# A change to a kernel

A Trainium2 kernel in Tile. Each change is traced through the code before it is run; then its result is given, and at the end why.

## The inputs

From the reference program:

~~~python
D_MODEL = 1024
BATCH = 1
SEQ = 256
DEPTH = 2
N_A_LAYERS = DEPTH // 2
N_B_LAYERS = DEPTH - N_A_LAYERS
A_CHUNK = 128
A_GROUPS = 8
A_WIDTH = 2 * D_MODEL
A_GROUP_DIM = A_WIDTH // A_GROUPS
B_HEADS = 16
B_HEAD_DIM = D_MODEL // B_HEADS
B_BLOCK = 256
B_TOPK = 3
B_QCHUNK = 32
N_EXPERTS = 64
TOP_K = 8
N_GROUPS = 8
TOPK_GROUPS = 4
EXPERT_DIM = 256
SHARED_DIM = 256
ROUTED_SCALE = 2.5
MOE_ROW_BLOCK = 128
RMS_EPS = 1e-6
LN_EPS = 1e-5
NEG_INF = -1e30
kernel_name = 'hybrid_gmlp_moba_moe_yoco'
_drawn_inputs = setup_inputs
def setup_inputs(seed: int = 0) -> dict:
    key = jax.random.key(seed)
    ks = jax.random.split(key, 32)
    f32 = jnp.float32
    def nrm(k, shape, s):
        return jax.random.normal(k, shape, f32) * s
    D = D_MODEL
    return {
        'x': nrm(ks[0], (BATCH, SEQ, D), 1.0),
        'c': nrm(ks[1], (BATCH, D), 1.0),
        'ada_w': nrm(ks[2], (DEPTH, D, 6 * D), 0.2 * D ** -0.5),
        'ada_b': nrm(ks[3], (DEPTH, 6 * D), 0.02),
        'norm_mix': 1.0 + nrm(ks[4], (DEPTH, D), 0.02),
        'norm_ffn': 1.0 + nrm(ks[5], (DEPTH, D), 0.02),
        'a_w_in': nrm(ks[6], (N_A_LAYERS, D, 2 * A_WIDTH), D ** -0.5),
        'a_b_in': nrm(ks[7], (N_A_LAYERS, 2 * A_WIDTH), 0.02),
        'a_ln_g': 1.0 + nrm(ks[8], (N_A_LAYERS, A_WIDTH), 0.02),
        'a_ln_b': nrm(ks[9], (N_A_LAYERS, A_WIDTH), 0.02),
        'a_w_s': nrm(ks[10], (N_A_LAYERS, A_GROUPS, A_CHUNK, A_CHUNK), 0.5 * A_CHUNK ** -0.5),
        'a_b_s': 1.0 + nrm(ks[11], (N_A_LAYERS, A_GROUPS, A_CHUNK), 0.02),
        'a_w_out': nrm(ks[12], (N_A_LAYERS, A_WIDTH, D), A_WIDTH ** -0.5),
        'kv_norm': 1.0 + nrm(ks[13], (D,), 0.02),
        'kv_ada_w': nrm(ks[14], (D, 2 * D), 0.2 * D ** -0.5),
        'kv_ada_b': nrm(ks[15], (2 * D,), 0.02),
        'kv_w_k': nrm(ks[16], (D, D), D ** -0.5),
        'kv_w_v': nrm(ks[17], (D, D), D ** -0.5),
        'b_w_q': nrm(ks[18], (N_B_LAYERS, D, D), D ** -0.5),
        'b_w_o': nrm(ks[19], (N_B_LAYERS, D, D), D ** -0.5),
        'moe_router': nrm(ks[20], (DEPTH, D, N_EXPERTS), D ** -0.5),
        'moe_bias': nrm(ks[21], (DEPTH, N_EXPERTS), 0.01),
        'moe_w_gate': nrm(ks[22], (DEPTH, N_EXPERTS, D, EXPERT_DIM), D ** -0.5),
        'moe_w_up': nrm(ks[23], (DEPTH, N_EXPERTS, D, EXPERT_DIM), D ** -0.5),
        'moe_w_down': nrm(ks[24], (DEPTH, N_EXPERTS, EXPERT_DIM, D), EXPERT_DIM ** -0.5),
        'sh_w_gate': nrm(ks[25], (DEPTH, D, SHARED_DIM), D ** -0.5),
        'sh_w_up': nrm(ks[26], (DEPTH, D, SHARED_DIM), D ** -0.5),
        'sh_w_down': nrm(ks[27], (DEPTH, SHARED_DIM, D), SHARED_DIM ** -0.5),
        'final_norm': 1.0 + nrm(ks[28], (D,), 0.02),
    }
def setup_inputs(seed=0):
    import zlib
    import numpy as np
    out = dict(_drawn_inputs(seed))
    spreads = {}
    factors = {'norm_mix': 8.0,
     'norm_ffn': 3.374,
     'a_b_in': 8.0,
     'a_ln_g': 8.0,
     'a_ln_b': 8.0,
     'a_b_s': 8.0,
     'kv_norm': 8.0,
     'kv_ada_w': 3.145,
     'kv_ada_b': 8.0,
     'final_norm': 2.739}
    for name, (base, spread) in spreads.items():
        noise = np.random.default_rng([zlib.crc32(name.encode()), seed]).standard_normal(out[name].shape)
        drawn = base * np.exp(spread * noise) if base else spread * noise
        out[name] = __import__('jax').numpy.asarray(drawn.astype(out[name].dtype))
    for name, factor in factors.items():
        out[name] = (out[name] * factor).astype(out[name].dtype)
    return out
~~~

## The kernel

This version passes the check below. Parts that the changes do not touch are left out, as marked.

~~~python
from contextlib import ExitStack, nullcontext
import concourse.bass as bass
import concourse.tile as tile
from concourse import mybir
from concourse.bass import ds
from concourse._compat import with_exitstack
F32 = mybir.dt.float32
F32R = mybir.dt.float32r
BF16 = mybir.dt.bfloat16
I32 = mybir.dt.int32
AF = mybir.ActivationFunctionType
ALU = mybir.AluOpType
AX = mybir.AxisListType
P = 128
D = 1024
KT = 8
NE = 64
NJ = 96
RMS_EPS = 1e-6
# ... lines 20 to 25 stand in the diff
    n = NE - s0
    dyn = [160, 128, 128, 128] + [96] * 7 + [64] * 18
    dyn += [32] * (n - len(dyn))
    caps += dyn[:n]
    odd = [k for k in range(s0, NE) if caps[k] % 64]
    items = [[k] for k in range(s0, NE) if caps[k] % 64 == 0]
    first = [list(range(a, min(a + 2, s0))) for a in range(0, s0, 2)]
    for p in first:
        if len(p) == 1 and caps[p[0]] % 64:
# ... lines 35 to 38 left out
    items.sort(key=cost)
# ... lines 40 to 50 left out
    for k in seq:
        c = caps[k]
        base = 0
# ... lines 54 to 64 left out
    for blk in blocks:
        if len(blk) == 1:
            k, base, _ = blk[0]
            units += [(k, base), (k, base + 32)]
        else:
            for s in blk:
                units.append((s[0], s[1]) if s else (NE + 1, 0))
    while len(units) % 8:
# ... lines 73 to 78 stand in the diff
    import numpy as np
    cols = []
    at = 0
    def add(name, a):
        nonlocal at
        a = np.broadcast_to(np.asarray(a, np.float32), (P, np.shape(a)[-1]))
        _TAB[name] = (at, a.shape[1])
        at += a.shape[1]
        cols.append(a)
    p = np.arange(P)[:, None]
    add("iota", np.arange(P)[None, :])
# ... lines 90 to 96 stand in the diff
        ub = np.array([u[1] for u in units])
        nb = len(units) // 2
        s = np.arange(P) % 64
        idx = np.stack([ub[2 * b + s // 32] + s % 32 + 1 for b in range(nb)], axis=1)
        add(f"idx{l}", idx)
        e = np.arange(NE)
        key = np.where(e < STATIC[l], (NE - e) * 32768, NE - 1 - e)
        add(f"key{l}", key[None, :])
        add(f"kcol{l}", np.concatenate([key, key])[:, None])
        add(f"caps{l}", np.array(caps)[None, :])
# ... lines 107 to 114 left out
def tile_model(ctx: ExitStack, tc: tile.TileContext, A: dict, out: bass.AP):
    nc = tc.nc
    V, S, G, T = nc.vector, nc.scalar, nc.gpsimd, nc.tensor
    cst = ctx.enter_context(tc.tile_pool(name="cst", bufs=1))
    wp = ctx.enter_context(tc.tile_pool(name="wp", bufs=1))
    big = ctx.enter_context(tc.tile_pool(name="big", bufs=5))
    sb = ctx.enter_context(tc.tile_pool(name="sb", bufs=1))
    ps = ctx.enter_context(tc.tile_pool(name="ps", bufs=4, space=bass.MemoryType.PSUM))
    uid = [0]
    def nm(s):
        uid[0] += 1
        return f"{s}_{uid[0]}"
    def b8(shape=(P, KT, 256), dt=F32):
        return big.tile(list(shape), dt, tag="b8", name=nm("b8"))
    def s2(shape, dt=F32):
        return sb.tile(list(shape), dt, tag="s2", name=nm("s2"), bufs=6)
    def h1(shape, dt=F32):
        return sb.tile(list(shape), dt, tag="h1", name=nm("h1"), bufs=5)
    def sm(shape, dt=F32, tag="sm", bufs=5):
        return sb.tile(list(shape), dt, tag=tag, name=nm(tag), bufs=bufs)
    def g4(shape, dt=F32):
        return sb.tile(list(shape), dt, tag="g4", name=nm("g4"), bufs=2)
    def wk(shape=(P, 512), dt=F32):
        return ps.tile(list(shape), dt, tag="wk", name=nm("wk"), bufs=4)
    def accs():
        return [ps.tile([P, 512], F32, tag="acc", name=nm("acc"), bufs=4) for _ in range(4)]
    issued = []
    def after(back=1):
        return tc.issue_after(issued[-back]) if len(issued) >= back else nullcontext()
    def load_w(src, n=6144, xa=None, xb=None):
        wa = wb = None
        with after():
            if n >= 4096:
                wa = (xa or wp).tile([P, 4096], F32, tag="wa", name=nm("wa"), bufs=2 if xa else 3)
                ins = nc.sync.dma_start(wa, src[:, 0:4096])
            if n % 4096:
                wb = (xb or wp).tile([P, 2048], F32, tag="wb", name=nm("wb"), bufs=1 if xb else 3)
                ins = nc.sync.dma_start(wb, src[:, n - 2048:n])
        issued.append(ins.ins)
        return wa, wb
    def load_cols(src, i, n, k=KT):
        wa, wb = load_w(src[:, i * 6144:i * 6144 + n], n)
        if wa is not None:
            wa = wa.rearrange("p (k n) -> p k n", k=k)
        if wb is not None:
# ... lines 160 to 176 stand in the diff
    tab = cst.tile([P, NTAB], F32, name="tab")
    def tb(name, rows=P):
        a, n = _TAB[name]
        return tab[0:rows, a:a + n]
# ... lines 181 to 184 left out
    G.memset(onesf, 1.0)
    ident = cst.tile([P, P], F32, name="ident")
# ... lines 187 to 189 left out
    onesb = cst.tile([P, P], BF16, name="onesb")
# ... lines 191 to 194 left out
    G.affine_select(tri, onesb, [[1, P]], ALU.is_ge, 0.0, base=0, channel_multiplier=-1)
# ... lines 196 to 200 left out
    G.iota(pidxb, [[0, 1]], base=0, channel_multiplier=1, allow_small_or_imprecise_dtypes=True)
    cs = cst.tile([P, KT], F32, name="cs")
    S.activation(cs, pkc("c"), AF.Silu)
    def ada_block(wsrc, biasT, i, dstT, nt=3, gate=None, quiet=False):
        wa, wb = load_w(wsrc, 6144 if nt == 3 else 4096)
        wav = wa.rearrange("p (k n) -> p k n", k=KT)
        sa = s2((P, 512))
        if not quiet:
            V.tensor_scalar(wav[:, 0, :], wav[:, 0, :], cs[:, 0:1], None, ALU.mult)
            for k in range(1, KT):
                V.scalar_tensor_tensor(sa if k == KT - 1 else wav[:, 0, :], wav[:, k, :], cs[:, k:k + 1],
                                       wav[:, 0, :], ALU.mult, ALU.add)
        sb_ = None
        sums = [(wav, sa)] if quiet else []
        if wb is not None:
# ... lines 216 to 226 stand in the diff
        def part(c, n):
            return sa[:, c:c + n] if c < 512 else sb_[:, c - 512:c - 512 + n]
        def finish():
            n = 2 * min([nt] + list(gate or {}))
            for a, b in ((0, min(4, n)), (4, n)):
                if a >= b:
                    continue
                pt = wk((P, b - a))
                for q in range(a, b):
                    T.matmul(pt[:, q - a:q - a + 1], part(q * P, P), onesf[:, 0:1], start=True, stop=True)
                V.tensor_tensor(dstT[:, 6 * i + a:6 * i + b], pt, biasT[:, 6 * i + a:6 * i + b], ALU.add)
            for j, (r, dst) in (gate or {}).items():
                pg = wk((P, 256))
# ... lines 240 to 244 left out
    adaT = [cst.tile([P, 32], F32, name=f"adaT{l}") for l in range(2)]
    kvT = cst.tile([P, 16], F32, name="kvT")
    g1 = [None, None]
    g2 = [None, None]
    def ada(l, i, quiet=False):
        gate = {}
        for j in range(3):
            n = 3 * i + j - 16
            if n == 0:
                g1[l] = g4((P, D))
            if n == 4:
                g2[l] = g4((P, D))
            if n >= 0:
                gate[j] = (8 * l + n, (g1 if n < 4 else g2)[l][:, 256 * (n % 4):256 * (n % 4) + 256])
        return ada_block(A["wada"][l, i], pkc(f"adab{l}"), i, adaT[l], 3, gate, quiet)
    def kvada(i, quiet=False):
        n = 768 if i < 2 else 512
        return ada_block(A["wkva"][:, i * 6144:i * 6144 + n * 8], pkc("kvab"), i, kvT, n // 256, None, quiet)
    def scale_of(sc, norm, name):
# ... lines 264 to 290 stand in the diff
                    T.transpose(pt[:, cc, tt * P:(tt + 1) * P], rt[:, tt, c * P:(c + 1) * P], ident)
                o.append(pt[:, cc, :])
        return o
    def feature_major(rt, a, b):
        o = b8()
        for c, pt in enumerate(transposed(rt)):
            if c % 2 == 0:
                V.tensor_scalar(o[:, c, :], pt, a[:, c:c + 1], b[:, c:c + 1], ALU.mult, ALU.add)
# ... lines 299 to 306 stand in the diff
                t = h1((P, 256))
                V.scalar_tensor_tensor(t, pt, a[:, c:c + 1], hi[:, c, :], ALU.mult, ALU.subtract)
                V.tensor_scalar(lo[:, c, :], t, b[:, c:c + 1], None, ALU.add)
    def project_T(w, src, ep, pool):
        for q in range(w.shape[2] // P):
            h = halves(w[:, :, q * P:(q + 1) * P], pool)
            pu = wk((P, 256))
            for k in range(KT):
                mm3(pu, [h[:, 0, k, :], h[:, 1, k, :]], [src[0][:, k, :], src[1][:, k, :]], k == 0, k == KT - 1)
            ep(q, pu)
    def project(w, src, ep, pool, banks=None):
        for q in range(w.shape[2] // 256):
            pv = [wk((P, 256)) for _ in range(2)]
            for kh in range(2):
                h = halves(w[:, 4 * kh:4 * kh + 4, q * 256:(q + 1) * 256], pool)
                for tt in range(2):
                    for k in range(4):
                        kk = 4 * kh + k
                        c = slice(tt * P, (tt + 1) * P)
                        mm3(pv[tt], [src[0][:, kk, c], src[1][:, kk, c]], [h[:, 0, k, :], h[:, 1, k, :]], kk == 0, kk == KT - 1)
            for tt in range(2):
                ep(q, tt, pv[tt])
    def residual(x, acc, g):
        tmp = []
        for q in range(4):
            tmp.append(s2((P, 512)))
            hs = slice(512 * (q % 2), 512 * (q % 2) + 512)
            V.tensor_tensor(tmp[q], acc[q], g[:, hs], ALU.mult)
# ... lines 335 to 341 stand in the diff
        NU = len(units)
        nblk = len(blocks)
        sc2 = scale_of(adaT[l][:, 24:32], pkc(f"nffn{l}"), f"sc2_{l}")
        sh2 = adaT[l][:, 16:24]
        rw = s2((P, KT, NE))
# ... lines 347 to 353 stand in the diff
            for k in range(KT):
                T.matmul(pl[:, tt, :], hT[:, k, tt * P:(tt + 1) * P], rw[:, k, :], start=(k == 0), stop=(k == KT - 1))
# ... lines 356 to 363 stand in the diff
        ch = om([P, 2, NE])
        V.tensor_tensor(ch, sc, eb.unsqueeze(1).to_broadcast([P, 2, NE]), ALU.add)
        mx = om([P, 2, NE])
        for tt in range(2):
# ... lines 368 to 371 left out
        V.tensor_tensor(gs, mxv[:, :, :, 0], mxv[:, :, :, 1], ALU.add)
        gm = om([P, 2, 8], tag="t2", bufs=6)
        gr = om([P, 2, 8], tag="t2", bufs=6)
        for tt in range(2):
            V.max(gm[:, tt, :], gs[:, tt, :])
        V.memset(gm[:, :, 4:8], -3.0e38)
        for tt in range(2):
# ... lines 379 to 385 left out
        for tt in range(2):
            V.max(t8[:, tt, :], cm[:, tt, :])
        for tt in range(2):
# ... lines 389 to 391 left out
        pc = wk((P, 2, NE))
        T.matmul(pc[:, 0, :], tri, sel[:, 0, :], start=True, stop=True)
        T.matmul(pc[:, 1, :], tri, sel[:, 1, :], start=True, stop=False)
        T.matmul(pc[:, 1, :], onesb, sel[:, 0, :], start=False, stop=True)
        pn = wk((NE, NE + 2))
        for tt in range(2):
            T.matmul(pn[:, 0:NE], c64b, sel[:, tt, :], start=(tt == 0), stop=(tt == 1))
        for tt in range(2):
            T.matmul(pn[:, NE:NE + 1], sel[:, tt, :], c64b[:, 0:1], start=(tt == 0), stop=(tt == 1))
# ... lines 401 to 409 stand in the diff
        jk = om([NE, NE])
        V.tensor_scalar(jk, keyr, keyc, 0.0, ALU.is_gt, ALU.add, accum_out=rank)
        pr = om([NE, NE], BF16, tag="pr", bufs=1)
        V.tensor_scalar(pr, tb("iota", NE)[:, 0:NE], rank, None, ALU.is_equal)
        po = wk((1, NE))
        T.matmul(po, pidxb, pr, start=True, stop=True)
        order = om([1, NE], I32, tag="order", bufs=1)
        V.tensor_copy(order, po)
        pst = wk((NE, 256))
        for tt in range(2):
            T.matmul(pst[:, tt * P:(tt + 1) * P], slot[:, tt, :], identb, start=True, stop=True)
# ... lines 421 to 434 stand in the diff
            V.scalar_tensor_tensor(wsel[:, tt, :], cr[:, tt, :], -2.5e38, sc[:, tt, :], ALU.is_lt, ALU.mult,
                                   accum_out=wsum[:, tt:tt + 1])
        wrec = om([P, 2], tag="t1", bufs=8)
        V.reciprocal(wrec, wsum)
        for tt in range(2):
            V.tensor_scalar(wsel[:, tt, :], wsel[:, tt, :], wrec[:, tt:tt + 1], 2.5, ALU.mult, ALU.mult)
        pgt = wk((NE, 256))
        for tt in range(2):
            T.transpose(pgt[:, tt * P:(tt + 1) * P], wsel[:, tt, :], ident)
        GT = om([NE, 256], tag="GT", bufs=1)
        S.copy(GT, pgt)
        pgu = wk((P, 2, NU))
        for tt in range(2):
            T.matmul(pgu[:, tt, :], GT[:, tt * P:(tt + 1) * P], puf, start=True, stop=True)
        gu = om([P, 2, NU, 2], F32R, tag="gu", bufs=1)
        V.tensor_copy(gu[:, :, :, 0], pgu)
# ... lines 451 to 457 stand in the diff
        jk3 = om([NE, 4], tag="t2", bufs=6)
        V.tensor_scalar(jk3, tb("m64", NE), exc, 0.0, ALU.is_lt, ALU.add, accum_out=ovf)
        ovb = om([NE, 1], BF16, tag="ovb", bufs=1)
        V.tensor_copy(ovb, ovf)
        pv = wk((NE, 2))
        T.matmul(pv[:, 0:1], tris, ovb, start=True, stop=True)
        T.matmul(pv[:, 1:2], onesb[0:NE, 0:NE], ovb, start=True, stop=True)
        ost = om([NE, 2], tag="t1", bufs=8)
        V.tensor_copy(ost, pv)
        ints = om([1, NJ + 1], I32, tag="ints", bufs=1)
        V.tensor_copy(ints[:, NJ:NJ + 1], ost[0:1, 1:2])
        tj = om([NE, NJ])
        V.tensor_scalar(tj, tb("iota", NE)[:, 0:NJ], ost[:, 0:1], None, ALU.subtract)
        inb = om([NE, NJ])
        V.tensor_scalar(inb, tj, 0.0, None, ALU.is_ge)
        ohj = om([NE, NJ], tag="ohj", bufs=1)
        V.scalar_tensor_tensor(ohj, tj, ovf, inb, ALU.is_lt, ALU.mult)
        bmj = om([NE, NJ], tag="bmj", bufs=1)
# ... lines 476 to 480 left out
        T.matmul(pe, pidxb, ohjb, start=True, stop=True)
        V.tensor_copy(ints[:, 0:NJ], pe)
        ends = [f() for f in quiet[:NPRE]]
        swa, swb = load_w(A["wsh"][l], 6144, None if l else own, None if l else own)
        swa = swa.rearrange("p (k n) -> p k n", k=KT)
        swb = swb.rearrange("p (k n) -> p k n", k=2)
        ends += [f() for f in quiet[NPRE:]]
        weights = {}
        def get_w(k):
            while k not in weights:
                kk = seq[len(weights)]
                if kk < STATIC[l]:
                    src = A["wexp"][l * NE + kk]
                else:
                    with after(3):
                        e = nc.sync.value_load(order[0:1, kk:kk + 1], min_val=0, max_val=NE - 1)
                    src = A["wexp"][ds(e + l * NE, 1)].rearrange("o p n -> p (o n)")
                n = len(weights)
# ... lines 499 to 513 stand in the diff
                for tt in range(2):
                    T.matmul(pw[:, q, :], oh[:, tt, q * P:(q + 1) * P],
                             gu[:, tt, u0 + 4 * q:u0 + 4 * q + 4, :].rearrange("p u i -> p (u i)"),
                             start=(tt == 0), stop=(tt == 1))
            wm = om([P, 2, 8], tag="t2", bufs=6)
            V.tensor_tensor(wm, pw, tb("wmask").unsqueeze(1).to_broadcast([P, 2, 8]), ALU.mult)
            wr = om([P, 2], tag="t1", bufs=8)
            V.tensor_reduce(wr, wm, AX.X, ALU.add)
# ... lines 522 to 525 left out
        def gather(g, c):
            oh, pu, ws, hg = groups[g]
            pg = wk((P, 2, 256))
# ... lines 529 to 536 left out
            S.activation(hg[:, 2 * c + 1, :], pg[:, 1, :], AF.Identity, bias=sh2[:, 2 * c + 1:2 * c + 2],
                         scale=sc2[:, 2 * c + 1:2 * c + 2])
        def gate_up(hsrc, segs):
            pg = wk((P, 256))
            for k in range(KT):
                for q in range(2):
                    for a, n, w in segs:
                        T.matmul(pg[64 * q + a:64 * q + a + n, :], hsrc(k, a, a + n), w[0][:, k, q * 256:(q + 1) * 256],
                                 start=(k == 0), stop=(k == KT - 1))
            return pg
        def act(pg, wcol):
            hd = h1((P, 256))
            S.activation(hd[64:128, :], pg[0:64, :], AF.Silu)
            V.scalar_tensor_tensor(hd[64:128, :], pg[64:128, :], wcol, hd[64:128, :], ALU.mult, ALU.mult)
            return hd
        def flip(hd):
            pt = wk((P, 2, 64))
            for k in range(2):
                T.transpose(pt[:, k, :], hd[64:128, k * P:(k + 1) * P], ident[64:128, 64:128])
            ht = om([P, 2, 64], tag="ht", bufs=2)
            S.copy(ht, pt)
            return ht
        def down(ht, segs):
            py = wk()
            for k in range(2):
                for q in range(2):
# ... lines 563 to 574 stand in the diff
            for q in range(2):
                T.matmul(pp[64 * q:64 * q + 64, :], pu, slotT, start=True, stop=True)
            st = h1((P, 256), F32R)
            V.tensor_scalar(st, pp, idx, None, ALU.is_equal)
            return st
        def scatter(st, t01):
            for tt in range(2):
                for hf in range(2):
                    T.matmul(acc[2 * tt + hf], st[:, tt * P:(tt + 1) * P], t01[hf], start=False, stop=True,
                             skip_group_check=True)
# ... lines 585 to 588 left out
            if blk[1] is None:
                return [(0, 64, get_w(blk[0][0]))]
            return [(0, 32, get_w(blk[0][0])), (32, 32, get_w(blk[1][0]))]
        ng = NU // 8
# ... lines 593 to 599 stand in the diff
                for k in range(KT):
                    T.matmul(pg[:, q, :], swa[:, k, q * 256 + f * P:q * 256 + (f + 1) * P], hT[:, k, :],
                             start=(k == 0), stop=(k == KT - 1))
# ... lines 603 to 614 stand in the diff
            st_ht, st_y, st_s = {}, {}, {}
            segs = {}
            for b in range(b0, b1 + 2):
                if b < b1:
                    g, j = divmod(b, 4)
                    if j == 0 and g + 1 < ng:
                        prep(g + 1)
                    segs[b] = segs_of(b)
                    hg = groups[g][3]
                    pg = gate_up(lambda k, a0, a1: hg[:, k, j * 64 + a0:j * 64 + a1], segs[b])
                    hd = act(pg, groups[g][2][64:128, j // 2, j % 2:j % 2 + 1])
                if b0 <= b - 1 < b1:
# ... lines 627 to 688 stand in the diff
        return tc.tile_pool(name=name, bufs=1, reuse_waits="tile")
    later = [lambda i=i: ada(0, i) for i in range(3, 8)]
    later += [lambda: kvada(0)]
# ... lines 692 to 697 left out
    with phase("pb") as pool:
        ends = [ada(0, 0)]
        nc.sync.dma_start(xt, A["x"].rearrange("(a p) d -> p a d", p=P))
        ends += [ada(0, 1), ada(0, 2)]
        nc.sync.dma_start(gb, A["gb"])
        for f in ends:
            f()
        wT = pool.tile([P, 8, P], F32, tag="wT", name="wT")
# ... lines 706 to 712 stand in the diff
        v = [b8((P, 2048)) for _ in range(2)]
        t2 = b8((P, 16, P))
        for q in range(4):
            lnb = s2((2, 512))
            V.memset(lnb, 1.0)
            nc.sync.dma_start(lnb[0:1, :], A["lnb"][:, q * 512:(q + 1) * 512])
            rsb = h1((2, 256))
            nc.sync.dma_start(rsb[1:2, :], A["bs"][:, q * 256:(q + 1) * 256])
            pr = wk((1, 256))
            T.matmul(pr, onesf[:, 0:1], wT[:, 2 * q:2 * q + 2, :].rearrange("s g t -> s (g t)"), start=True, stop=True)
            V.tensor_copy(rsb[0:1, :], pr)
            pt = wk((P, 4, P))
# ... lines 725 to 753 left out
        for tt in range(2):
# ... lines 755 to 764 left out
        acc = accs()
        dc = 0
        for i in range(3):
            wa, wb = load_cols(A["wout"], i, 6144 if i < 2 else 4096, 4)
            for q in range(6 if wb is not None else 4):
# ... lines 770 to 782 left out
                for tt in range(2):
                    for hf in range(2):
                        cs_ = slice(tt * P, (tt + 1) * P)
                        ns_ = slice(hf * 512, (hf + 1) * 512)
                        mm3(acc[2 * tt + hf], [y[:, 0, cs_], y[:, 1, cs_]], [h[:, 0, 0, ns_], h[:, 1, 0, ns_]],
                            dc == 0, dc == 15)
                dc += 1
            fill()
        fill(0)
        residual(xt, acc, g1[0])
# ... lines 793 to 809 stand in the diff
        kT = b8()
        vt = b8((P, 2, D))
        def k_out(c, pu):
            S.copy(kT[:, c, :], pu)
        def v_out(c, tt, pv):
            (V.tensor_copy if tt else S.copy)(vt[:, tt, c:c + 256], pv)
        project_T(got[0][0], hk, k_out, pool)
        project_T(got[0][1], hk, lambda q, pu: k_out(4 + q, pu), pool)
# ... lines 818 to 823 left out
        oT = (b8(dt=F32R), b8(dt=F32R))
        def ac(shape):
            return ps.tile(list(shape), F32, tag="acc", name=nm("acc"), bufs=4)
# ... lines 827 to 880 left out
        project_T(got[2][1], hq, attend, pool)
        fill()
        wa, wb = qkvo(3)
        project_T(wa, hq, lambda q, pu: attend(2 + q, pu), pool)
        fill()
        project_T(wb, hq, lambda q, pu: attend(6 + q, pu), pool)
        wa, wb = qkvo(4)
        fill(0)
# ... lines 889 to 912 stand in the diff
    def cols(v):
        return np.ascontiguousarray(v.reshape(-1, P).T)
    def kmajor(w):
        return w.reshape(-1, P, w.shape[1]).transpose(1, 0, 2)
# ... lines 917 to 964 left out
    A = {k: nc.dram_tensor(f"in_{k}_dram", v.shape, mybir.dt.from_np(v.dtype), kind="ExternalInput").ap()
         for k, v in lay.items()}
# ... lines 967 to 971 left out
~~~

## The check

Each version is built for the chip and then run in the instruction-level simulator with its race detector on. The run must end, and the outputs must be finite and agree with the reference within bounds. A version can fail by a data race, a semaphore race, a deadlock, NaN or inf, wrong values, a read of memory that it has not written, or a refusal by the build. The simulator fills memory that was never written with NaN and refuses most reads of bytes that still belong to an earlier tile. Tile gives a tile its slot at its first write; tiles of one tag take their slots in the order in which the code first writes them, while other ready work may be reordered; a deadlock over slots is found when the kernel is built. The race detector takes semaphore waits and drains, with what follows from them, as order. Queue order serves between TensorE's matmuls and transposes, except in the row-tile case below; on another engine it does not order a compute instruction's write after an earlier compute instruction's read, whatever the distance. It also counts as data races, when nothing orders them, two engines on one PSUM bank and 32-partition quadrant, reads included; two matmuls from different row tiles of one tiling mode into one bank and quadrant; and two Pool instructions in which different Q7 cores both read or both write the same 16 partitions, the cores being counted from each operand's start partition. A wait on an engine's compute instruction covers its earlier compute instructions. Most reads of SBUF or PSUM bytes last written under another tensor's name are refused, padding included.

## Change 1, to the kernel above

~~~diff
--- before.py
+++ after.py
@@ -20,6 +20,7 @@
 LN_EPS = 1e-5
 STATIC = (3, 3)
 NPRE = 3
+SDOWN = 2
 LAG = 3.0
 def _plan(s0):
     caps = [96] * s0
@@ -73,6 +74,7 @@
         units.append((NE + 1, 0))
     return caps, seq, blocks, units
 PLANS = [_plan(s) for s in STATIC]
+SAME = [STATIC.index(s) for s in STATIC]
 NUS = [len(p[3]) for p in PLANS]
 _TAB = {}
 def _tab():
@@ -90,7 +92,7 @@
     add("half", p % 64 + 1)
     add("wmask", np.repeat((p // 32 == np.arange(4)[None, :]), 2, axis=1))
     add("m64", 64.0 * np.arange(4)[None, :])
-    for l in range(2):
+    for l in sorted(set(SAME)):
         caps, seq, blocks, units = PLANS[l]
         add(f"rk{l}", np.array([u[0] for u in units])[None, :])
         add(f"base{l}", np.array([u[1] for u in units])[None, :])
@@ -160,17 +162,17 @@
             wb = wb.rearrange("p (k n) -> p k n", k=k if k == KT else 2)
         return wa, wb
     nsplit = [0]
-    def halves(src, pool):
+    def halves(src, pool, eng=None):
         a, b = src.shape[1], src.shape[2]
         t = pool.tile([P, 2, a, b], F32R, tag="scr", name=nm("scr"), bufs=4)
         S.copy(t[:, 0], src)
         nsplit[0] += 1
-        (G if nsplit[0] % 4 == 0 else V).tensor_tensor(t[:, 1], src, t[:, 0], ALU.subtract)
+        (eng or (G if nsplit[0] % 4 == 0 else V)).tensor_tensor(t[:, 1], src, t[:, 0], ALU.subtract)
         return t
     def mm3(out, lhs, rhs, start, stop):
-        T.matmul(out, lhs[0], rhs[0], start=start, stop=False)
-        T.matmul(out, lhs[0], rhs[1], start=False, stop=False)
-        T.matmul(out, lhs[1], rhs[0], start=False, stop=stop)
+        T.matmul(out, lhs[0], rhs[0], start=start, stop=False, skip_group_check=True)
+        T.matmul(out, lhs[0], rhs[1], start=False, stop=False, skip_group_check=True)
+        T.matmul(out, lhs[1], rhs[0], start=False, stop=stop, skip_group_check=True)
     pk = cst.tile([P, NPK], F32, name="pk")
     nc.sync.dma_start(pk, A["pk"])
     xt = cst.tile([P, 2, D], F32, name="xt")
@@ -216,11 +218,8 @@
             sb_ = h1((P, 256))
             sums.append((wb.rearrange("p (k n) -> p k n", k=KT), sb_))
         for w, o in sums:
-            if quiet:
-                for k in range(KT):
-                    S.activation(w[:, k, :], w[:, k, :], AF.Copy, scale=cs[:, k:k + 1])
-            else:
-                G.tensor_tensor(w, w, cs.unsqueeze(2).to_broadcast([P, KT, w.shape[2]]), ALU.mult)
+            for k in range(KT):
+                S.activation(w[:, k, :], w[:, k, :], AF.Copy, scale=cs[:, k:k + 1])
             for k in (4, 2):
                 G.tensor_tensor(w[:, 0:k, :], w[:, 0:k, :], w[:, k:2 * k, :], ALU.add)
             G.tensor_tensor(o, w[:, 0, :], w[:, 1, :], ALU.add)
@@ -264,27 +263,41 @@
         a = cst.tile([P, KT], F32, name=name)
         V.scalar_tensor_tensor(a, sc, 1.0, norm, ALU.add, ALU.mult)
         return a
-    def rstd_of(x, junk):
-        ss = sm([P, 4], tag="t1", bufs=8)
-        for q in range(4):
-            tt, hs = q // 2, slice(512 * (q % 2), 512 * (q % 2) + 512)
-            S.activation(junk[:, tt, hs], x[:, tt, hs], AF.Square, accum_out=ss[:, q:q + 1])
+    def pieces(x):
+        return [x[:, q // 2, 512 * (q % 2):512 * (q % 2) + 512] for q in range(4)]
+    def rstd_of(xs, junk):
         ms = sm([P, 2], tag="t1", bufs=8)
-        V.tensor_tensor(ms, ss[:, 0:4:2], ss[:, 1:4:2], ALU.add)
-        V.tensor_scalar(ms, ms, 1.0 / D, RMS_EPS, ALU.mult, ALU.add)
+        ss = sm([P, 2], tag="t1", bufs=8)
+        st = sm([P, 2, 6], tag="st", bufs=1)
+        for q in range(2):
+            V.bn_stats(st[:, q, :], xs[q])
+            S.activation(pieces(junk)[2 + q], xs[2 + q], AF.Square, accum_out=ss[:, q:q + 1])
+        mv = sm([P, 2], tag="t1", bufs=8)
+        V.bn_aggr(mv, st)
+        V.scalar_tensor_tensor(ms[:, 0:1], mv[:, 0:1], mv[:, 0:1], mv[:, 1:2], ALU.mult, ALU.add)
+        V.scalar_tensor_tensor(ms[:, 1:2], ss[:, 0:1], 1.0, ss[:, 1:2], ALU.mult, ALU.add)
+        V.tensor_scalar(ms[:, 1:2], ms[:, 1:2], 1.0 / D, None, ALU.mult)
+        V.tensor_scalar(ms, ms, RMS_EPS, None, ALU.add)
         r = sm([P, 2], tag="t1", bufs=8)
         G.tensor_tensor(r, ms, mhalf, ALU.pow)
         return r
-    def normed(x):
+    def normed(xs):
         rt = b8((P, 2, D))
-        r = rstd_of(x, rt)
-        V.tensor_scalar(rt[:, 0, :], x[:, 0, :], r[:, 0:1], None, ALU.mult)
-        S.activation(rt[:, 1, :], x[:, 1, :], AF.Copy, scale=r[:, 1:2])
+        r = rstd_of(xs, rt)
+        ro = pieces(rt)
+        for q in (0, 2, 1, 3):
+            if q < 2:
+                V.tensor_scalar(ro[q], xs[q], r[:, 0:1], None, ALU.mult)
+            else:
+                S.activation(ro[q], xs[q], AF.Copy, scale=r[:, 1:2])
         return rt, r
-    def transposed(rt, tag="wk"):
+    def keep(xs):
+        for q, o in enumerate(pieces(xt)):
+            (V.tensor_copy if q % 2 else S.copy)(o, xs[q])
+    def transposed(rt, tags=("wk",) * 4):
         o = []
         for c2 in range(KT // 2):
-            pt = ps.tile([P, 2, 256], F32, tag=tag, name=nm(tag), bufs=4)
+            pt = ps.tile([P, 2, 256], F32, tag=tags[c2], name=nm(tags[c2]), bufs=4)
             for cc in range(2):
                 for tt in range(2):
                     c = 2 * c2 + cc
@@ -299,8 +312,8 @@
             else:
                 S.activation(o[:, c, :], pt, AF.Identity, bias=b[:, c:c + 1], scale=a[:, c:c + 1])
         return o
-    def feature_major_halves(rt, mods, outs, tag="wk"):
-        pts = transposed(rt, tag)
+    def feature_major_halves(rt, mods, outs, tags=("wk",) * 4):
+        pts = transposed(rt, tags)
         for (hi, lo), (a, b) in zip(outs, mods):
             for c, pt in enumerate(pts):
                 S.activation(hi[:, c, :], pt, AF.Identity, bias=b[:, c:c + 1], scale=a[:, c:c + 1])
@@ -335,7 +348,7 @@
         for q, eng in enumerate((V, V, V, V)):
             xs = x[:, q // 2, 512 * (q % 2):512 * (q % 2) + 512]
             eng.tensor_tensor(xs, xs, tmp[q], ALU.add)
-    def moe(l, own, quiet):
+    def moe(l, own, xs, inps, quiet):
         def om(shape, dt=F32, tag="sm", bufs=5):
             return own.tile(list(shape), dt, tag=tag, name=nm(tag), bufs=bufs)
         caps, seq, blocks, units = PLANS[l]
@@ -347,7 +360,7 @@
         nc.sync.dma_start(rw, A["router"][l].rearrange("p (k e) -> p k e", k=KT))
         eb = om([P, NE], tag="eb", bufs=1)
         nc.sync.dma_start(eb, A["ebias"][l:l + 1, :].to_broadcast([P, NE]))
-        rt, r = normed(xt)
+        rt, r = normed(xs)
         hT = feature_major(rt, sc2, sh2)
         pl = wk((P, 2, NE))
         for tt in range(2):
@@ -356,8 +369,11 @@
         rh = b8((P, 2, D), F32R)
         rl = b8((P, 2, D), F32R)
         for tt in range(2):
-            S.activation(rh[:, tt, :], xt[:, tt, :], AF.Copy, scale=r[:, tt:tt + 1])
+            for hf in range(2):
+                S.activation(rh[:, tt, 512 * hf:512 * hf + 512], xs[2 * tt + hf], AF.Copy, scale=r[:, tt:tt + 1])
             V.tensor_tensor(rl[:, tt, :], rt[:, tt, :], rh[:, tt, :], ALU.subtract)
+        if inps:
+            keep(xs)
         sc = om([P, 2, NE])
         S.activation(sc, pl, AF.Tanh, scale=0.5)
         V.tensor_scalar(sc, sc, 0.5, 0.5, ALU.mult, ALU.add)
@@ -401,9 +417,9 @@
         slot = om([P, 2, NE], BF16, tag="slot", bufs=1)
         V.tensor_tensor(slot, pc, sel, ALU.mult)
         keyr = om([NE, NE])
-        V.tensor_tensor(keyr, pn[:, 0:NE], tb(f"key{l}", NE), ALU.add)
+        V.tensor_tensor(keyr, pn[:, 0:NE], tb(f"key{SAME[l]}", NE), ALU.add)
         keyc = om([NE, 1], tag="t1", bufs=8)
-        V.tensor_tensor(keyc, pn[:, NE:NE + 1], tb(f"kcol{l}", NE), ALU.add)
+        V.tensor_tensor(keyc, pn[:, NE:NE + 1], tb(f"kcol{SAME[l]}", NE), ALU.add)
         cnt = om([NE, 1], tag="cnt", bufs=1)
         V.tensor_scalar(cnt, pn[:, NE:NE + 1], 1.0 / 64.0, None, ALU.mult)
         rank = om([NE, 1], tag="rank", bufs=1)
@@ -421,14 +437,14 @@
         slotT = om([NE, 256], BF16, tag="slotT", bufs=1)
         V.tensor_copy(slotT, pst)
         puf = om([NE, NU], tag="puf", bufs=1)
-        V.tensor_scalar(puf, tb(f"rk{l}", NE), rank, None, ALU.is_equal)
+        V.tensor_scalar(puf, tb(f"rk{SAME[l]}", NE), rank, None, ALU.is_equal)
         pub = om([NE, NU], BF16, tag="pub", bufs=1)
         V.tensor_copy(pub, puf)
         psu = wk((P, 2, NU))
         for tt in range(2):
             T.matmul(psu[:, tt, :], slotT[:, tt * P:(tt + 1) * P], pub, start=True, stop=True)
         slotU = om([P, 2, NU], tag="slotU", bufs=1)
-        V.tensor_tensor(slotU, psu, tb(f"base{l}").unsqueeze(1).to_broadcast([P, 2, NU]), ALU.subtract)
+        V.tensor_tensor(slotU, psu, tb(f"base{SAME[l]}").unsqueeze(1).to_broadcast([P, 2, NU]), ALU.subtract)
         wsel = om([P, 2, NE])
         wsum = om([P, 2], tag="t1", bufs=8)
         for tt in range(2):
@@ -451,7 +467,7 @@
         V.tensor_tensor(gu[:, :, :, 1], pgu, gu[:, :, :, 0], ALU.subtract)
         capc = om([NE, 1], tag="t1", bufs=8)
         jk2 = om([NE, NE])
-        V.scalar_tensor_tensor(jk2, pr, 1.0, tb(f"caps{l}", NE), ALU.mult, ALU.mult, accum_out=capc)
+        V.scalar_tensor_tensor(jk2, pr, 1.0, tb(f"caps{SAME[l]}", NE), ALU.mult, ALU.mult, accum_out=capc)
         exc = om([NE, 1], tag="t1", bufs=8)
         V.tensor_tensor(exc, cnt, capc, ALU.subtract)
         ovf = om([NE, 1], tag="t1", bufs=8)
@@ -499,15 +515,28 @@
                 wa, wb = load_w(src, 6144, own if n % 5 in (2, 4) else None, own if n % 4 == 3 else None)
                 weights[kk] = (wa.rearrange("p (k n) -> p k n", k=KT), wb.rearrange("p (k n) -> p k n", k=2))
             return weights[k]
+        gate = g2[l]
+        G.tensor_tensor(swb, swb, gate.unsqueeze(1).to_broadcast([P, 2, D]), ALU.mult)
+        acc = []
+        def begin():
+            acc.extend(accs())
+            for q, x in enumerate(pieces(xt)):
+                T.matmul(acc[q], ident, x, start=True, stop=True, skip_group_check=True)
+        def shared_down():
+            for k in range(2):
+                for tt in range(2):
+                    for hf in range(2):
+                        T.matmul(acc[2 * tt + hf], hid[:, k, tt * P:(tt + 1) * P], swb[:, k, hf * 512:(hf + 1) * 512],
+                                 start=False, stop=True, skip_group_check=True)
         groups = {}
         def prep(g):
             u0 = 8 * g
-            oh = s2((P, 2, 256), F32R)
+            oh = om([P, 2, 256], F32R, tag="oh", bufs=1)
             V.tensor_tensor(oh.rearrange("p t (u i) -> p t u i", i=32),
                             slotU[:, :, u0:u0 + 8].unsqueeze(3).to_broadcast([P, 2, 8, 32]),
                             tb("iota")[:, 1:33].unsqueeze(1).unsqueeze(1).to_broadcast([P, 2, 8, 32]), ALU.is_equal)
             pu = om([NE, 8, 32], BF16, tag="pu", bufs=2)
-            V.tensor_scalar(pu, tb(f"rk{l}", NE)[:, u0:u0 + 8].unsqueeze(2).to_broadcast([NE, 8, 32]),
+            V.tensor_scalar(pu, tb(f"rk{SAME[l]}", NE)[:, u0:u0 + 8].unsqueeze(2).to_broadcast([NE, 8, 32]),
                             rank, None, ALU.is_equal)
             pw = wk((P, 2, 8))
             for q in range(2):
@@ -563,12 +592,16 @@
                     for a, n, w in segs:
                         T.matmul(py[64 * q + a:64 * q + a + n, :], ht[:, k, a:a + n], w[1][:, k, q * 512:(q + 1) * 512],
                                  start=(k == 0), stop=(k == 1))
+            yg = s2((P, 512))
+            for q in range(2):
+                V.tensor_tensor(yg[64 * q:64 * q + 64, :], py[64 * q:64 * q + 64, :],
+                                gate[64 * q:64 * q + 64, 512 * q:512 * q + 512], ALU.mult)
             t0 = s2((P, 512), F32R)
-            S.copy(t0[0:64, :], py[0:64, :])
-            V.tensor_tensor(t0[64:128, :], py[0:64, :], t0[0:64, :], ALU.subtract)
+            S.copy(t0[0:64, :], yg[0:64, :])
+            V.tensor_tensor(t0[64:128, :], yg[0:64, :], t0[0:64, :], ALU.subtract)
             t1 = s2((P, 512), F32R)
-            S.copy(t1[64:128, :], py[64:128, :])
-            V.tensor_tensor(t1[0:64, :], py[64:128, :], t1[64:128, :], ALU.subtract)
+            S.copy(t1[64:128, :], yg[64:128, :])
+            V.tensor_tensor(t1[0:64, :], yg[64:128, :], t1[64:128, :], ALU.subtract)
             return t0, t1
         def place(pu, idx):
             pp = wk((P, 256))
@@ -593,7 +626,7 @@
         prep(0)
         for c in range(4):
             gather(0, c)
-        hid = s2((P, 2, 256))
+        hid = g4((P, 2, 256))
         for f in range(2):
             pg = ps.tile([P, 2, 256], F32, tag="acc", name=nm("acc"), bufs=4)
             for q in range(2):
@@ -603,12 +636,6 @@
             sg = h1((P, 256))
             S.activation(sg, pg[:, 0, :], AF.Silu)
             V.tensor_tensor(hid[:, f, :], pg[:, 1, :], sg, ALU.mult)
-        acc = accs()
-        for k in range(2):
-            for tt in range(2):
-                for hf in range(2):
-                    T.matmul(acc[2 * tt + hf], hid[:, k, tt * P:(tt + 1) * P], swb[:, k, hf * 512:(hf + 1) * 512],
-                             start=(k == 0), stop=(k == 1), skip_group_check=True)
         for f in ends:
             f()
         def run(b0, b1):
@@ -627,62 +654,67 @@
                     st_y[b - 1] = down(st_ht.pop(b - 1), segs[b - 1])
                 if b < b1:
                     st_ht[b] = flip(hd)
-                    i0, _ = _TAB[f"idx{l}"]
+                    i0, _ = _TAB[f"idx{SAME[l]}"]
                     st_s[b] = place(groups[g][1][:, 2 * j:2 * j + 2, :].rearrange("e u i -> e (u i)"),
                                     tab[:, i0 + b:i0 + b + 1])
                 if b0 <= b - 2 < b1:
                     scatter(st_s.pop(b - 2), st_y.pop(b - 2))
                 if b < b1 and g + 1 < ng:
                     gather(g + 1, j)
+                if b == 1:
+                    begin()
+                if b == SDOWN:
+                    shared_down()
         nov = nc.values_load(ints[0:1, NJ:NJ + 1], min_val=0, max_val=NJ)
         run(0, nblk)
         issued.clear()
-        with tc.For_i(0, nov, 1, iteration_sync="staggered") as iv:
-            e = nc.sync.value_load(ints[0:1, ds(iv, 1)], min_val=0, max_val=NE - 1)
-            wa, wb = load_w(A["wexp"][ds(e + l * NE, 1)].rearrange("o p n -> p (o n)"), 6144, own, own)
-            w = (wa.rearrange("p (k n) -> p k n", k=KT), wb.rearrange("p (k n) -> p k n", k=2))
-            oc = om([NE, 2], tag="t1", bufs=8)
-            V.tensor_copy(oc[:, 0:1], ohj[:, ds(iv, 1)])
-            V.tensor_copy(oc[:, 1:2], bmj[:, ds(iv, 1)])
-            ob = om([NE, NE], BF16, tag="ob", bufs=1)
-            V.tensor_copy(ob, oc[:, 0:1].to_broadcast([NE, NE]))
-            bb = om([NE, P], BF16, tag="bb", bufs=1)
-            V.tensor_copy(bb, oc[:, 1:2].to_broadcast([NE, P]))
-            pq = wk((P, 8))
-            for tt in range(2):
-                T.matmul(pq[:, tt:tt + 1], slotT[:, tt * P:(tt + 1) * P], ob[:, 0:1], start=True, stop=True)
-                T.matmul(pq[:, 2 + tt:3 + tt], GT[:, tt * P:(tt + 1) * P], oc[:, 0:1], start=True, stop=True)
-            T.matmul(pq[:, 4:5], bb, onesb[0:NE, 0:1], start=True, stop=True)
-            q5 = om([P, 8], tag="q5", bufs=1)
-            V.tensor_copy(q5[:, 0:5], pq[:, 0:5])
-            V.tensor_scalar(q5[:, 0:2], q5[:, 0:2], q5[:, 4:5], None, ALU.subtract)
-            gr2 = om([P, 2, 2], F32R, tag="gr2", bufs=1)
-            V.tensor_copy(gr2[:, :, 0], q5[:, 2:4])
-            V.tensor_tensor(gr2[:, :, 1], q5[:, 2:4], gr2[:, :, 0], ALU.subtract)
-            oh = s2((P, 2, 2, 64), F32R)
-            for tt in range(2):
-                V.tensor_scalar(oh[:, tt], tb("iota")[:, 1:65].unsqueeze(1).to_broadcast([P, 2, 64]), q5[:, tt:tt + 1],
-                                None, ALU.is_equal)
-            pw = wk((P, 2))
-            for tt in range(2):
-                T.matmul(pw, oh[:, tt].rearrange("p r i -> p (r i)"), gr2[:, tt, :], start=(tt == 0), stop=(tt == 1))
-            wc = om([P, 1], tag="t1", bufs=8)
-            V.tensor_reduce(wc, pw, AX.X, ALU.add)
-            hg = s2((P, KT, 64))
-            for d in range(KT):
-                pg = wk((P, 64))
-                n = 0
+        with tc.If(nov > 0):
+            with tc.For_i(0, nov, 1) as iv:
+                e = nc.sync.value_load(ints[0:1, ds(iv, 1)], min_val=0, max_val=NE - 1)
+                wa, wb = load_w(A["wexp"][ds(e + l * NE, 1)].rearrange("o p n -> p (o n)"), 6144, own, own)
+                w = (wa.rearrange("p (k n) -> p k n", k=KT), wb.rearrange("p (k n) -> p k n", k=2))
+                oc = om([NE, 2], tag="t1", bufs=8)
+                V.tensor_copy(oc[:, 0:1], ohj[:, ds(iv, 1)])
+                V.tensor_copy(oc[:, 1:2], bmj[:, ds(iv, 1)])
+                ob = om([NE, NE], BF16, tag="ob", bufs=1)
+                V.tensor_copy(ob, oc[:, 0:1].to_broadcast([NE, NE]))
+                bb = om([NE, P], BF16, tag="bb", bufs=1)
+                V.tensor_copy(bb, oc[:, 1:2].to_broadcast([NE, P]))
+                pq = wk((P, 8))
                 for tt in range(2):
-                    for half in (rh, rl):
-                        T.matmul(pg, half[:, tt, d * P:(d + 1) * P], oh[:, tt, 0, :], start=(n == 0), stop=(n == 3))
-                        n += 1
-                V.tensor_scalar(hg[:, d, :], pg, sc2[:, d:d + 1], sh2[:, d:d + 1], ALU.mult, ALU.add)
-            sg = [(0, 64, w)]
-            pg = gate_up(lambda k, a0, a1: hg[:, k, a0:a1], sg)
-            y = down(flip(act(pg, wc[64:128, :])), sg)
-            ic = om([P, 1], tag="t1", bufs=8)
-            V.tensor_tensor(ic, tb("half"), q5[:, 4:5], ALU.add)
-            scatter(place(ob, ic), y)
+                    T.matmul(pq[:, tt:tt + 1], slotT[:, tt * P:(tt + 1) * P], ob[:, 0:1], start=True, stop=True)
+                    T.matmul(pq[:, 2 + tt:3 + tt], GT[:, tt * P:(tt + 1) * P], oc[:, 0:1], start=True, stop=True)
+                T.matmul(pq[:, 4:5], bb, onesb[0:NE, 0:1], start=True, stop=True)
+                q5 = om([P, 8], tag="q5", bufs=1)
+                V.tensor_copy(q5[:, 0:5], pq[:, 0:5])
+                V.tensor_scalar(q5[:, 0:2], q5[:, 0:2], q5[:, 4:5], None, ALU.subtract)
+                gr2 = om([P, 2, 2], F32R, tag="gr2", bufs=1)
+                V.tensor_copy(gr2[:, :, 0], q5[:, 2:4])
+                V.tensor_tensor(gr2[:, :, 1], q5[:, 2:4], gr2[:, :, 0], ALU.subtract)
+                oh = s2((P, 2, 2, 64), F32R)
+                for tt in range(2):
+                    V.tensor_scalar(oh[:, tt], tb("iota")[:, 1:65].unsqueeze(1).to_broadcast([P, 2, 64]), q5[:, tt:tt + 1],
+                                    None, ALU.is_equal)
+                pw = wk((P, 2))
+                for tt in range(2):
+                    T.matmul(pw, oh[:, tt].rearrange("p r i -> p (r i)"), gr2[:, tt, :], start=(tt == 0), stop=(tt == 1))
+                wc = om([P, 1], tag="t1", bufs=8)
+                V.tensor_reduce(wc, pw, AX.X, ALU.add)
+                hg = s2((P, KT, 64))
+                for d in range(KT):
+                    pg = wk((P, 64))
+                    n = 0
+                    for tt in range(2):
+                        for half in (rh, rl):
+                            T.matmul(pg, half[:, tt, d * P:(d + 1) * P], oh[:, tt, 0, :], start=(n == 0), stop=(n == 3))
+                            n += 1
+                    V.tensor_scalar(hg[:, d, :], pg, sc2[:, d:d + 1], sh2[:, d:d + 1], ALU.mult, ALU.add)
+                sg = [(0, 64, w)]
+                pg = gate_up(lambda k, a0, a1: hg[:, k, a0:a1], sg)
+                y = down(flip(act(pg, wc[64:128, :])), sg)
+                ic = om([P, 1], tag="t1", bufs=8)
+                V.tensor_tensor(ic, tb("half"), q5[:, 4:5], ALU.add)
+                scatter(place(ob, ic), y)
         issued.clear()
         return acc
     def phase(name):
@@ -706,7 +738,7 @@
         nc.sync.dma_start(wT, A["ws"].rearrange("s (g t) -> s g t", g=8))
         G.affine_select(wT, wT, [[0, 8], [1, P]], ALU.is_ge, 0.0, base=0, channel_multiplier=-1)
         scm = scale_of(adaT[0][:, 8:16], pkc("nmix0"), "scm0")
-        rt, _ = normed(xt)
+        rt, _ = normed(pieces(xt))
         hT = [pool.tile([P, KT, 256], F32R, tag="hh", name=nm("hh"), bufs=2) for _ in range(2)]
         feature_major_halves(rt, [(scm, adaT[0][:, 0:8])], [hT])
         uT = [b8() for _ in range(2)]
@@ -793,17 +825,17 @@
     def qkvo(i):
         return load_cols(A["wqkvo"], i, 6144 if i < 5 else 2048)
     with phase("pm0") as own:
-        acc = moe(0, own, [lambda i=i: kvada(i, True) for i in (1, 2)] + [lambda i=i: ada(1, i, True) for i in range(3)])
+        acc = moe(0, own, pieces(xt), False, [lambda i=i: kvada(i, True) for i in (1, 2)] + [lambda i=i: ada(1, i, True) for i in range(3)])
     got = [qkvo(i) for i in range(3)]
-    residual(xt, acc, g2[0])
     with phase("pe") as pool:
         later += [lambda i=i: ada(1, i) for i in range(3, 7)]
         scm = scale_of(adaT[1][:, 8:16], pkc("nmix1"), "scm1")
         sck = scale_of(kvT[:, 8:16], pkc("kvn"), "sck")
-        rt, _ = normed(xt)
+        rt, _ = normed(acc)
         hk = [b8(dt=F32R) for _ in range(2)]
         hq = [pool.tile([P, KT, 256], F32R, tag="hh", name=nm("hh"), bufs=2) for _ in range(2)]
-        feature_major_halves(rt, [(sck, kvT[:, 0:8]), (scm, adaT[1][:, 0:8])], [hk, hq], "acc")
+        keep(acc)
+        feature_major_halves(rt, [(sck, kvT[:, 0:8]), (scm, adaT[1][:, 0:8])], [hk, hq], ("wk", "wk", "acc", "acc"))
         msk = sm([P, P], tag="msk", bufs=1)
         G.memset(msk, 0.0)
         G.affine_select(msk, msk, [[-1, P]], ALU.is_ge, -1.0e30, base=0, channel_multiplier=1)
@@ -889,24 +921,34 @@
         _, wc = qkvo(5)
         attend(8, None)
         attend(9, None)
-        for w, c0 in ((wa, 0), (wb, 512), (wc, 768)):
-            def o_out(q, tt, pv, c0=c0):
-                c = c0 + 256 * q
-                tmp = h1((P, 256))
-                V.tensor_tensor(tmp, pv, g1[1][:, c:c + 256], ALU.mult)
-                xs = xt[:, tt, c:c + 256]
-                G.tensor_tensor(xs, xs, tmp, ALU.add)
-            project(w, oT, o_out, pool)
-    fn = g4((P, D))
+        acc = accs()
+        for q, x in enumerate(pieces(xt)):
+            T.matmul(acc[q], ident, x, start=True, stop=True, skip_group_check=True)
+        c = 0
+        for w in (wa, wb, wc):
+            for q in range(w.shape[2] // 256):
+                hf, off = divmod(c, 512)
+                for kh in range(2):
+                    wq = w[:, 4 * kh:4 * kh + 4, q * 256:(q + 1) * 256]
+                    G.tensor_tensor(wq, wq, g1[1][:, c:c + 256].unsqueeze(1).to_broadcast([P, 4, 256]), ALU.mult)
+                    h = halves(wq, pool, V)
+                    for tt in range(2):
+                        for k in range(4):
+                            cs_ = slice(tt * P, (tt + 1) * P)
+                            mm3(acc[2 * tt + hf][:, off:off + 256], [oT[0][:, 4 * kh + k, cs_], oT[1][:, 4 * kh + k, cs_]],
+                                [h[:, 0, k, :], h[:, 1, k, :]], False, True)
+                c += 256
+    with phase("pm1") as own:
+        acc = moe(1, own, acc, True, [lambda: ada(1, 7, True)])
+    fn = b8((P, D))
     nc.sync.dma_start(fn, A["fnorm"].to_broadcast([P, D]))
-    with phase("pm1") as own:
-        acc = moe(1, own, [lambda: ada(1, 7, True)])
-    residual(xt, acc, g2[1])
     yt = b8((P, 2, D))
-    r = rstd_of(xt, yt)
-    for tt in range(2):
-        V.scalar_tensor_tensor(yt[:, tt, :], xt[:, tt, :], r[:, tt:tt + 1], fn, ALU.mult, ALU.mult)
-        nc.sync.dma_start(out[tt * P:(tt + 1) * P, :], yt[:, tt, :])
+    r = rstd_of(acc, yt)
+    yo = pieces(yt)
+    for q in range(4):
+        c = slice(512 * (q % 2), 512 * (q % 2) + 512)
+        V.scalar_tensor_tensor(yo[q], acc[q], r[:, q // 2:q // 2 + 1], fn[:, c], ALU.mult, ALU.mult)
+        nc.sync.dma_start(out[q // 2 * P:(q // 2 + 1) * P, c], yo[q])
 def _layout(inputs):
     import numpy as np
     f = {k: np.asarray(v) for k, v in inputs.items()}
~~~

### Trace

1. Hunks in diff order.
- `SDOWN`, `SAME`: constants; one table set, since `STATIC = (3, 3)` gives `SAME = [0, 0]`.
- `halves` gains `eng`; `mm3` gains `skip_group_check`.
- `ada_block`: the weight products always run on ScalarE.
- `rstd_of`, `normed`, `keep`, `transposed`: take four 512-wide pieces, possibly in PSUM; new tag `st`; per-tile tags.
- `moe`: takes `xs`, `inps`; tables go by `SAME[l]`.
- New block: `gate = g2[l]`, an in-place product on `swb`, `begin`, `shared_down`; `oh` moves to `own`; `hid` moves to tag `g4`.
- `down`: adds `yg`. The overflow loop is wrapped in `tc.If` and loses the staggered form.
- Callers: `residual` after moe goes; the O projection accumulates in `acc`; `fn` moves to `b8`; the final norm reads `acc`.

2. Tables. `_tab` now loops `sorted(set(SAME))` = [0], so it adds only `rk0`, `base0`, `idx0`, `key0`, `kcol0`, `caps0`. Every printed use reads `{SAME[l]}` = 0, the `idx` lookup in `run` included. Plans 0 and 1 are built from the same argument 3, so the values agree. Closed.

3. `rstd_of` arithmetic. For q=0,1 `bn_stats` covers columns 0:512 and 512:1024 of token half 0; `bn_aggr` gives mean in `mv[:, 0:1]` and variance in `mv[:, 1:2]`. `mean*mean + var` is the mean square. For half 1, `ss[:,0:1]*1.0 + ss[:,1:2]` is divided by D. Then eps is added to both. Each V op has at most one PSUM tensor input. The values are right.

4. Is the accumulator seeded before it is added to? In `run`, b=0 has neither. At b=1, `b0 <= b-2` is 0 <= -1, false, so no scatter; then `begin()` issues four `T.matmul(acc[q], ident, x, start=True...)`, 512 columns each, which set the bits over the whole bank. At b=2 `scatter` adds block 0 and then `shared_down()` runs. All later ones have `start=False`. Each tile owns a bank, so no second first matmul clears another's bits. This stands.

5. PSUM slots of tag `acc` (4). In moe 1, `xs` is the O projection's four tiles; their readers are `normed(xs)`, the `rh` activations and `keep(xs)`, all before the two `hid` tiles `pg` of tag `acc`. Those two are read by Silu and the product before `begin` asks for four. In phase pe, `keep(acc)` comes before the two "acc" transposes. No cycle appears.

6. `down`: `yg[64*q:64*q+64] = py * gate` uses gate columns 512q. One PSUM input, one SBUF input, both starting at partition 64q. `t0[64:128] = yg[0:64] - t0[0:64]` has both SBUF inputs at partition 0; `t1[0:64]` has both at 64. The differing-quadrant hazard that the Trainium skill's VectorE page describes does not arise. q=0 carries output columns 0:512 and q=1 512:1024, matching gate.

7. O projection. `wa` is [P,8,512], `wb` and `wc` [P,8,256]; c runs 0, 256, 512, 768, giving (hf, off) = (0,0), (0,256), (1,0), (1,256). Each `wq` is scaled by `g1[1]` columns c:c+256 on GpSimd, SBUF only, then split. Adds go onto the identity-seeded banks. Correct.

8. Slots of tag `g4` (2). First writes in order: `g1[0]`, `g2[0]`, `hid` of moe 0, `g1[1]`, `g2[1]`, `hid` of moe 1. `hid` 0 takes the slot of `g1[0]`, last read in `residual(xt, acc, g1[0])`. `g1[1]` and `g2[1]` take those of `hid` 0 and `g2[0]`. `hid` 1 takes that of `g1[1]`, free after the O projection. No cycle, but `g2[1]` therefore lies in a slot which earlier tiles filled.

9. Who writes `g2[l]` before the new `G.tensor_tensor(swb, swb, gate.unsqueeze(1)...)`? In `ada`, `n = 3*i + j - 16`; n=4 creates `g2[l]`, and n=4..7 write columns 256*(n%4). For i=6: n=2,3,4, so column block 0:256 of g2. For i=7: n=5,6,7, so columns 256:1024. For l=0, `later` has `range(3, 8)`, so i=7 is included, and `fill(0)` stands before moe 0. Whether `fill(0)` drains everything is in left-out lines, but moe 0 gets only `kvada` and `ada(1, 0..2)` as quiet, so nothing for `g2[0]` remains there.

10. For l=1, `later += ... range(3, 7)` stops at i=6. Block i=7 comes only as `moe(1, own, acc, True, [lambda: ada(1, 7, True)])`. Inside moe, `ends = [f() for f in quiet[:NPRE]]` calls `ada(1, 7, True)`, which makes the sums and returns `finish`. The writes of `dst` belong to the gate loop inside `finish`. `finish` is called only by
`for f in ends: f()`, which stands after the `hid` loop, just before `def run`.

11. The new product is traced right after `get_w`, before `prep(0)`, the gathers and `hid`. So in code order it reads all 1024 columns of `g2[1]`, while only 0:256 have been written under that name. Could Tile order it after the later write? Tile tracks read-after-write by the traced accesses; a write traced later than the read becomes a write-after-read, so it waits for the read. Columns 256:1024 hold bytes of the slot's former tile (`g2[0]` or `hid` of moe 0). The read fails on every schedule. The old code read `g2[1]` only in `residual`, long after `ends`.

12. The other new reader, `yg` in `down`, runs inside `run`, after `ends`, so it sees the full gate. Only the `swb` product is early.

13. Remaining: the `tc.If` around `For_i` uses `nov` from `values_load`; scatter inside still adds to live `acc`. In code order `fn` and `yt` in `b8` are written after moe 1's `rh` and `rl` are done. `oh` with one buffer in `own`: `gather(g+1, ...)` ends at j=3, before `prep(g+2)` next rewrites it. No fault seen that precedes step 11.

14. Weighing: build legality, slots and PSUM use show no fault in the printed lines. The certain one is the GpSimd product in moe 1 reading three quarters of `g2[1]` before `finish` of `ada(1, 7)` writes them. The simulator should refuse it as bytes still belonging to another tile, before wrong values could reach the output.

Verdict before the run: it reads memory that it has not written, or goes out of bounds (chance of passing: 4 in 100).

### Result

The version read memory that it had not written, or went out of bounds.

~~~text
RuntimeError: Attempt to read data for sbuf tensor g4_1455_8655 (id: 992) accessed memory that's potentially conflicting with
  - g4_133_1119 (line 138, id: 110)
~~~

## Trying a fix

Step 11 found this fault: `g4_1455_8655` (id 992) is `g2[1]`, read by the `swb` product before `ada(1, 7)`'s `finish` fills it; `g4_133_1119` (id 110) is its slot's earlier tile. The product must follow the `ends` loop.

~~~diff
--- before.py
+++ after.py
@@ -517,5 +517,4 @@
             return weights[k]
         gate = g2[l]
-        G.tensor_tensor(swb, swb, gate.unsqueeze(1).to_broadcast([P, 2, D]), ALU.mult)
         acc = []
         def begin():
@@ -639,4 +638,5 @@
         for f in ends:
             f()
+        G.tensor_tensor(swb, swb, gate.unsqueeze(1).to_broadcast([P, 2, D]), ALU.mult)
         def run(b0, b1):
             st_ht, st_y, st_s = {}, {}, {}
~~~

With the product after `ends`, all four column blocks of `g2[1]` are written first, and Tile makes the product wait for them. `shared_down` still follows it, inside `run`. No tile is added, and `swb` was already held until `shared_down`, so slot counts stay as they were in a version that built. What remains is a fault that the early stop hid, in the second layer's blocks, the overflow branch or the final norm. Chance of passing: 82 in 100.

The patched version passed the check.

The run confirms that the product, placed after the `ends` loop, meets no unwritten gate bytes in the simulator; the patched version was not run on a chip. This cures the fault and keeps the folded gate. Moving the `ends` loop up, to before the product's old place, would give the same order of write and read; that version was not run. The message does not print the name `g2[1]`, but the patch moves only the product, whose one operand of tag `g4` is `gate = g2[l]`, and its pass bears the link out.

## Why change 1 failed

Two rules decide it: Tile's dependencies follow the accesses as traced, and, by the check's text, most reads of bytes last written under another tensor's name are refused, as this one was. On a chip (not run) the program order is the same, so `swb` would be scaled by stale gate values in three quarters of the output columns: wrong results, no error. Before the change, `g2[1]` was read only in `residual(xt, acc, g2[1])`, after `moe` returned.

The trace in hindsight. Steps 9 to 11 decided it: gate indices by hand, the call of `finish`, then the traced position of the product.

Step 11 is inexact in one alternative: "Columns 256:1024 hold bytes of the slot's former tile (`g2[0]` or `hid` of moe 0)". `hid` is (P, 2, 256), 512 columns, so in that slot it covers only 256:512 of the range; by step 8's order of slots, 512:1024 would still be `g1[0]`'s. The outcome is unchanged. Step 1 is false where it says that in `ada_block` "the weight products always run on ScalarE": when `quiet` is false, the `wav` products still run on VectorE through `V.tensor_scalar` and `V.scalar_tensor_tensor`, and only the products over `wb` moved to ScalarE. It is also false where it lists `transposed` among the functions that take four pieces: `transposed` still takes `rt`, and only its tags changed. Neither has a bearing on the fault.

Step 10 rested on left-out lines for the write of `dst`, step 9 for `fill(0)`, and step 13 for the body of `gather`. The message settles that a read of a `g4` tile met an earlier `g4` tile's bytes; the patched version's pass supports the clean verdicts of the other steps in the simulator only.

To carry over. When a read of a tile moves earlier in the code, as when a late multiply by a gate is folded into weights, list what writes each range that it reads, deferred closures included, and check that each of those writes is traced before the new read for every layer, not just the first.
